# A change to a kernel

A Trainium2 kernel in Tile for eight cores. Each change is traced through the code before it is run; then its result is given, and at the end why.

## The inputs

From the reference program:

~~~python
D_MODEL = 1024
BATCH = 1
SEQ = 1024
DEPTH = 1
FOX_HEADS = 8
FOX_HEAD_DIM = 64
FOX_WIDTH = FOX_HEADS * FOX_HEAD_DIM
Q_BLOCK = 128
RWKV_HEADS = 8
RWKV_HEAD_DIM = 64
RWKV_WIDTH = RWKV_HEADS * RWKV_HEAD_DIM
DECAY_LORA = 64
AAA_LORA = 64
GATE_LORA = 128
LN_X_EPS = 64e-5
N_BRANCHES = 2
SHIFT_WIDTH = 3 * RWKV_WIDTH + DECAY_LORA + AAA_LORA + GATE_LORA
IN_SPLITS = [FOX_WIDTH, 2 * FOX_WIDTH, 3 * FOX_WIDTH, 3 * FOX_WIDTH + FOX_HEADS,
             3 * FOX_WIDTH + FOX_HEADS + SHIFT_WIDTH]
D_IN = 3 * FOX_WIDTH + FOX_HEADS + SHIFT_WIDTH + N_BRANCHES * D_MODEL
RWKV_SPLITS = [RWKV_WIDTH, 2 * RWKV_WIDTH, 3 * RWKV_WIDTH, 3 * RWKV_WIDTH + DECAY_LORA,
               3 * RWKV_WIDTH + DECAY_LORA + AAA_LORA]
N_GROUPS = 4
EXPERTS_PER_GROUP = 8
N_EXPERTS = N_GROUPS * EXPERTS_PER_GROUP
TOP_K = 2
D_EXPERT = 512
MOE_BLOCK = 128
NORM_EPS = 1e-6
kernel_name = 'fox_rwkv7_hmoe_adaln_block'
~~~

The reference program's inputs, by name, type and shape, before any split over the cores:

~~~text
x: bfloat16 [1, 1024, 1024]
c: bfloat16 [1, 1024]
ada_w: bfloat16 [1, 1024, 6144]
ada_b: bfloat16 [1, 6144]
norm1_g: bfloat16 [1, 1024]
w_in: bfloat16 [1, 1024, 5384]
fox_forget_b: bfloat16 [1, 8]
shift_mu: bfloat16 [1, 1792]
rwkv_w0: bfloat16 [1, 512]
rwkv_w2: bfloat16 [1, 64, 512]
rwkv_a0: bfloat16 [1, 512]
rwkv_a2: bfloat16 [1, 64, 512]
rwkv_g2: bfloat16 [1, 128, 512]
rwkv_k_k: bfloat16 [1, 512]
rwkv_k_a: bfloat16 [1, 512]
rwkv_r_k: bfloat16 [1, 8, 64]
ln_x_g: bfloat16 [1, 512]
ln_x_b: bfloat16 [1, 512]
w_out_fox: bfloat16 [1, 512, 1024]
w_out_rwkv: bfloat16 [1, 512, 1024]
w_o: bfloat16 [1, 1024, 1024]
norm2_g: bfloat16 [1, 1024]
router_group_w: bfloat16 [1, 1024, 4]
router_group_b: bfloat16 [1, 4]
router_expert_w: bfloat16 [1, 1024, 32]
router_expert_b: bfloat16 [1, 32]
exp_w1: bfloat16 [1, 32, 1024, 512]
exp_w3: bfloat16 [1, 32, 1024, 512]
exp_w2: bfloat16 [1, 32, 512, 1024]
final_g: bfloat16 [1024]
~~~

## The kernel

This version passes the check below. Parts that the changes do not touch are left out, as marked.

~~~python
import ml_dtypes
import numpy as np
from concourse import mybir, bass
from concourse.libnrt import TRN2_NUM_CORES_PER_NODE, PhysicalAddress, logical_to_physical_core_id
from concourse.replica_groups import get_dma_mask_from_physical
F32 = mybir.dt.float32
BF = mybir.dt.bfloat16
F16 = mybir.dt.float16
I32 = mybir.dt.int32
U32 = mybir.dt.uint32
A = mybir.ActivationFunctionType
O = mybir.AluOpType
AX = mybir.AxisListType
RG = [list(range(8))]
AXES = ("core_a", "core_b", "hbm")
DBG = False
DBG_NAMES = []
def input_shard_spec():
    return {
        "fox_forget_b": (None, AXES),
        "rwkv_w0": (None, AXES),
        "rwkv_a0": (None, AXES),
# ... lines 23 to 28 left out
        "rwkv_a2": (None, None, AXES),
        "rwkv_g2": (None, None, AXES),
        "exp_w1": (None, AXES, None, None),
        "exp_w3": (None, AXES, None, None),
        "exp_w2": (None, AXES, None, None),
    }
_SZ = {F32: 4, BF: 2, F16: 2, I32: 4, U32: 4}
class Arena:
    def __init__(self, pool, lo, hi):
        self.pool, self.lo, self.hi, self.cur, self.top = pool, lo, hi, lo, lo
    def t(self, shape, dt, name):
        n = _SZ[dt]
        for s in shape[1:]:
            n *= s
        n = (n + 31) // 32 * 32
        off = self.cur
        self.cur += n
        self.top = max(self.top, self.cur)
        assert self.cur <= self.hi, (name, self.cur, self.hi)
        return self.pool.tile(list(shape), dt, name=name, offset=off)
    def reset(self, to=None):
        self.cur = self.lo if to is None else to
def _consts():
    i = np.arange(128)
    s, t = i[:, None], i[None, :]
    parts = {}
    parts["mstrict"] = (s < t)
    parts["mincl"] = (s <= t)
    for k in range(7):
        d = 1 << k
        parts["lm%d" % k] = (s // (2 * d) == t // (2 * d)) & ((s // d) % 2 == 1) & ((t // d) % 2 == 0)
    parts["causal"] = np.where(t <= s, 0.0, -1e30)
    parts["iota"] = np.broadcast_to(t, (128, 128))
    names = list(parts)
    return names, np.concatenate([np.asarray(parts[n], np.float32) for n in names], axis=1).astype(ml_dtypes.bfloat16)
def kernel(tc, ins, outs):
    nc = tc.nc
    pid = nc.partition_id()
    V, S, G, T = nc.vector, nc.scalar, nc.gpsimd, nc.tensor
    cnames, carr = _consts()
    ctab = nc.inline_tensor(carr)
    idtab = nc.inline_tensor(np.eye(128, dtype=np.float32))
    notfirst = nc.inline_tensor(np.array([[0.0]] + [[1.0]] * 7, np.float32))
    tokid = np.zeros((128, 17), np.float32)
    tokid[:, 0:16:2] = np.arange(8)[None, :] * 128
    tokid[:, 1:16:2] = np.arange(128)[:, None] + 1
    tokid[:, 16] = 1024 + np.arange(128)
    ttab = nc.inline_tensor(tokid)
    H2d = nc.dram_tensor("h2_all", [1024, 1024], BF)
    modd = nc.dram_tensor("mod_rows", [48, 128], F32)
    Yd = [nc.dram_tensor("y_mine%d" % h, [1152, 512], BF) for h in range(2)]
    def dump(name, tile_ap, shape):
        if DBG:
            d = nc.dram_tensor("dbg_" + name, list(shape), tile_ap.dtype)
            DBG_NAMES.append("dbg_" + name)
            idx = tuple(slice(None) for _ in shape)
            nc.sync.dma_start(out=d[idx], in_=tile_ap)
    w_in = ins["w_in"][0]
    wk = w_in.rearrange("(k p) c -> p k c", p=128)
    K = 1024
    with tc.sbuf_pool(name="sb", bufs=1) as pool, tc.psum_pool(name="psp", bufs=8) as pp:
        P = Arena(pool, 0, 54 * K + 512)
        EX = Arena(pool, 111 * K, 207 * K)
        Gr = Arena(pool, 54 * K + 512, 86 * K + 512)
        R1 = Arena(pool, 86 * K + 512, 135 * K)
        R2 = Arena(pool, 135 * K, 207 * K + 512)
        LGa = Arena(pool, 135 * K, 143 * K)
        FX = Arena(pool, 143 * K, 155 * K)
        FX2 = FX
        R2.cur = 155 * K
        def ps(shape, dt=F32, name="ps", tag="ps"):
            return pp.tile(list(shape), dt, name=name, tag=tag, bufs={"ps": 4, "fx": 3, "gt": 1}[tag])
        ET = mybir.EngineType
        cT = P.t([128, 8], BF, "cT")
        nc.sync.dma_start(out=cT[:], in_=ins["c"][0].rearrange("(k p) -> p k", p=128))
        ident = P.t([128, 128], F32, "ident")
        nc.scalar.dma_start(out=ident[:], in_=idtab[:, :])
        adaw = ins["ada_w"][0].rearrange("(k p) c -> p k c", p=128)
        adaA = Gr.t([128, 8, 2, 128], BF, "adaA")
        for j, m in enumerate((1, 0)):
            nc.sync.dma_start(out=adaA[:, :, m, :], in_=adaw[:, :, bass.ds(pid * 128 + m * 1024, 128)])
        adab = P.t([128, 6], BF, "adab")
        nc.scalar.dma_start(out=adab[:], in_=ins["ada_b"][0].rearrange("(m r p) -> p r m", p=128, r=8)[:, bass.ds(pid, 1), :])
        n1g = P.t([128, 8], BF, "n1g")
        nc.scalar.dma_start(out=n1g[:], in_=ins["norm1_g"][0].rearrange("(k p) -> p k", p=128))
        Wraw = R1.t([128, 8, 642], BF, "Wraw")
        for c0, sl in ((64, bass.ds(pid * 64 + 2056, 64)), (0, bass.ds(pid * 64 + 1544, 64))):
            nc.sync.dma_start(out=Wraw[:, :, c0:c0 + 64], in_=wk[:, :, sl])
        xst = [Gr.t([128, 1024], BF, "xst%d" % i) for i in range(8)]
        xin = ins["x"][0]
        def load_x(i):
            nc.sync.dma_start(out=xst[i][:], in_=xin[i * 128:(i + 1) * 128, :])
        load_x(0)
        adaB = Gr.t([128, 8, 4, 128], BF, "adaB")
        prm = P.t([16, 128], BF, "prm")
        V.memset(prm[:], 0.0)
        nf = P.t([128, 1], F32, "nf")
        cst = P.t([128, carr.shape[1]], BF, "cst")
        C = {n: cst[:, i * 128:(i + 1) * 128] for i, n in enumerate(cnames)}
# ... lines 128 to 134 left out
        rbias = P.t([128, 36], BF, "rbias")
        tid = P.t([128, 17], F32, "tid")
        mu = ins["shift_mu"]
        rows = [mu[0:1, bass.ds(pid * 64, 64)], mu[0:1, bass.ds(pid * 64 + 512, 64)], mu[0:1, bass.ds(pid * 64 + 1024, 64)],
                ins["rwkv_w0"][0:1, :], ins["rwkv_a0"][0:1, :], ins["rwkv_k_k"][0:1, :], ins["rwkv_k_a"][0:1, :],
                ins["rwkv_r_k"][0, 0:1, :]]
        for i, r in enumerate(rows):
            nc.gpsimd.dma_start(out=prm[i:i + 1, 0:64], in_=r)
        nc.gpsimd.dma_start(out=prm[8:10, :], in_=mu[0:1, 1536:1792].rearrange("o (a b) -> (o a) b", a=2))
        nc.gpsimd.dma_start(out=nf[:], in_=notfirst[bass.ds(pid, 1), 0:1].to_broadcast([128, 1]))
        def small_loads():
            for i in range(1, 8):
                load_x(i)
            nc.sync.dma_start(out=Wraw[:, :, 128:192], in_=wk[:, :, bass.ds(pid * 64 + 2568, 64)])
            nc.sync.dma_start(out=Wraw[:, :, 386:642], in_=wk[:, :, 3080:3336])
            nc.sync.dma_start(out=cst[:], in_=ctab[:, :])
            for c0, sl in ((320, bass.ds(pid * 64 + 1024, 64)), (192, bass.ds(pid * 64, 64)), (256, bass.ds(pid * 64 + 512, 64))):
                nc.sync.dma_start(out=Wraw[:, :, c0:c0 + 64], in_=wk[:, :, sl])
            nc.sync.dma_start(out=Wraw[:, :, 384:385], in_=wk[:, :, bass.ds(pid + 1536, 1)])
            nc.sync.dma_start(out=w2s[0:64, :], in_=ins["rwkv_w2"][0])
            nc.sync.dma_start(out=w2s[64:128, :], in_=ins["rwkv_a2"][0])
            for m in range(4):
                nc.sync.dma_start(out=adaB[:, :, m, :], in_=adaw[:, :, bass.ds(pid * 128 + (m + 2) * 1024, 128)])
            nc.sync.dma_start(out=n2g[:], in_=ins["norm2_g"][0].rearrange("(k p) -> p k", p=128))
            nc.sync.dma_start(out=fb[:], in_=ins["fox_forget_b"][0:1, :].to_broadcast([128, 1]))
            nc.sync.dma_start(out=g2s[:], in_=ins["rwkv_g2"][0])
            nc.sync.dma_start(out=lgr[:], in_=ins["ln_x_g"][0:1, :].to_broadcast([128, 64]))
            nc.sync.dma_start(out=lbr[:], in_=ins["ln_x_b"][0:1, :].to_broadcast([128, 64]))
            nc.sync.dma_start(out=rw[:, :, 0:4], in_=ins["router_group_w"][0].rearrange("(k p) c -> p k c", p=128))
            nc.sync.dma_start(out=rw[:, :, 4:36], in_=ins["router_expert_w"][0].rearrange("(k p) c -> p k c", p=128))
            nc.sync.dma_start(out=rbias[:, 0:4], in_=ins["router_group_b"][0:1, :].to_broadcast([128, 4]))
            nc.sync.dma_start(out=rbias[:, 4:36], in_=ins["router_expert_b"][0:1, :].to_broadcast([128, 32]))
            nc.sync.dma_start(out=tid[:], in_=ttab[:, :])
        identb = P.t([128, 128], BF, "identb")
        identh = P.t([128, 128], F16, "identh")
        mhalf = P.t([128, 8], F32, "mhalf")
        V.memset(mhalf[:], -0.5)
        ones = P.t([128, 128], F32, "ones")
        V.memset(ones[:], 1.0)
        xt_off = R1.cur
        xTp = R1.t([128, 64 + 8192], BF, "xTp")
        V.memset(xTp[:, 0:64], 0.0)
# ... lines 177 to 183 left out
        WW = [Whi, Wlo]
        vw_off = R1.cur
        VW = R1.t([128, 8, 2, 65], BF, "VW")
        rsh = R1.t([128, 512], F32, "rsh")
        junk = FX.t([128, 1024], BF, "junk")
        FX.reset()
        def bcast(dst, col, terms, n):
            for c in range(n):
                for q in range(terms):
                    T.matmul(dst(c), col(c, q), identb[:], start=q == 0, stop=q == terms - 1)
        def split(dst, src, tmp):
            n = dst.shape[2]
            V.tensor_copy(dst[:, :, 0], src)
            for q in range(1, n):
                V.tensor_tensor(tmp, src if q == 1 else tmp, dst[:, :, q - 1], O.subtract)
                V.tensor_copy(dst[:, :, q], tmp)
        def proj_hj(j, hook=None):
            o = ps([128, 512], name="pj")
            for k in range(8):
                if k == 4 and hook:
                    hook()
                for q in range(2):
                    for h in range(2):
                        T.matmul(o[64 * h:64 * h + 64, :], WW[q][:, k, 64 * j:64 * j + 64], xT[:, k, h * 512:(h + 1) * 512],
                                 start=k == 0 and q == 0, stop=k == 7 and q == 1)
            return o
        pb_off = R2.cur
        tmpA = [R2.t([128, 512], F32, "tmpA%d" % i) for i in range(2)]
        qt = [R2.t([128, 520], F32, "qt%d" % i) for i in range(2)]
        tmpB = R2.t([128, 512], F32, "tmpB")
        rkv = [R2.t([128, 512], F32, "rkv%d" % j) for j in range(3)]
        rr, kx, vv = rkv
        kk_off = R2.cur
        qk = R2.t([128, 1024], F32, "qk")
        kk = R2.t([128, 512], F32, "kk")
        def mix_a(j, o, m):
            q, t = qt[j % 2], tmpA[j % 2]
            V.tensor_tensor(q[:, 1:513], o[:], rsh[:], O.mult)
            V.tensor_copy(q[0:64, 0:1], nbias[0:64, j:j + 1])
            V.tensor_copy(q[64:128, 0:1], q[0:64, 512:513])
            S.activation(t[:], q[:, 0:512], A.Identity, scale=pc[m], bias=bias[:, j:j + 1])
        def mix_b(j, om):
            V.scalar_tensor_tensor(rkv[j][:], qt[j % 2][:, 1:513], pc[om], tmpA[j % 2][:], O.mult, O.add)
        def tok_sum(dst, src, tag="fx"):
            pst = [ps([128, 4], name="pst%d" % h, tag=tag) for h in range(2)]
            for c in range(4):
                for h in range(2):
                    T.matmul(pst[h][:, c:c + 1], src[64 * h:64 * h + 64, c * 128:(c + 1) * 128], ones[64 * h:64 * h + 64, 0:1], start=True, stop=True)
            for h in range(2):
                V.tensor_copy(dst[:, 4 * h:4 * h + 4], pst[h][:])
# ... lines 234 to 236 left out
        def modpart(w, lo, n, nm, gated=()):
# ... lines 238 to 241 left out
            mine = P.t([128, n], F32, "mine" + nm)
            V.tensor_reduce(mine[:], pm[:, 0:n, :], AX.X, O.add)
            V.tensor_tensor(mine[:], mine[:], adab[:, lo:lo + n], O.add)
            for g in gated:
# ... lines 246 to 252 left out
        mincl = P.t([128, 128], F32, "mincl")
        H2 = [slice(0, 64), slice(64, 128)]
        FL = []
        def fill(n=1):
            for _ in range(n):
                if FL:
                    FL.pop(0)()
        man = tc.manual_schedule(engines={ET.PE, ET.DVE, ET.Activation, ET.Pool})
        man.__enter__()
        if True:
            csf = P.t([128, 8], F32, "csf")
# ... lines 264 to 288 left out
            def xload(i):
                tp = ps([128, 8, 128], BF, "tp")
                for k in range(8):
                    T.transpose(tp[:, k, :], xst[i][:, k * 128:(k + 1) * 128], identb[:])
                V.tensor_copy(xT[:, :, i * 128:(i + 1) * 128], tp[:])
                S.activation(junk[:], xst[i][:], A.Square, accum_out=ss[:, i:i + 1])
# ... lines 295 to 302 left out
            for k in range(8):
                if k in (0, 3, 6):
                    S.activation(Whi[:, k, 0:128], Wraw[:, k, 0:128], A.Identity, scale=gs1[:, k:k + 1])
                else:
                    G.tensor_scalar(Whi[:, k, 0:128], Wraw[:, k, 0:128], gs1[:, k:k + 1], None, O.mult)
                V.scalar_tensor_tensor(Wlo[:, k, 0:128], Wraw[:, k, 0:128], gs1[:, k:k + 1], Whi[:, k, 0:128], O.mult, O.subtract)
                if k % 2 == 1:
                    xload(4 + k // 2)
            def scale_w(hi, lo, c0, c1, eng):
                n = c1 - c0
                f = qk[:, 0:8 * n].rearrange("p (k c) -> p k c", k=8)
                G.tensor_tensor(f, Wraw[:, :, c0:c1], gs1[:].unsqueeze(2).to_broadcast([128, 8, n]), O.mult)
                if eng is S:
                    S.copy(hi, f)
                else:
                    G.tensor_copy(hi, f)
                G.tensor_tensor(lo, f, hi, O.subtract)
# ... lines 320 to 334 left out
            split(rsq, rstd[:], tm8[:])
            V.tensor_reduce(bias[:], pb[:], AX.X, O.add)
            nbias = P.t([128, 4], F32, "nbias")
            V.tensor_scalar(nbias[:], bias[:], -1.0, None, O.mult)
# ... lines 339 to 341 left out
            for h in range(2):
                pr = ps([128, 4, 128], name="pr", tag="fx")
                bcast(lambda c: pr[:, c, :], lambda c, q: rsq[:, 4 * h + c, q:q + 1].to_broadcast([128, 128]), 3, 4)
                S.copy(rsb[:, h * 512:(h + 1) * 512], pr[:].rearrange("p c t -> p (c t)"))
                prs.append(pr)
# ... lines 347 to 349 left out
            yo = FX2.t([128, 8, 129], F32, "yo")
            hts_off = P.cur
            hTs = P.t([128, 2, 8, 129], BF, "hTs")
            for k in range(8):
# ... lines 354 to 364 left out
            def pst_mm():
                for h in range(2):
                    pst.append(ps([128, 4], name="pst%d" % h, tag="fx"))
                for c in range(4):
                    for h in range(2):
                        T.matmul(pst[h][:, c:c + 1], tmpB[H2[h], c * 128:(c + 1) * 128], ones[H2[h], 0:1], start=True, stop=True)
            xl = FX2.t([128, 2, 128], F32, "xl")
            LM = [P.t([128, 2, 128], BF, "LM%d" % j) for j in range(2)]
            def lora_mix(j, n):
                V.tensor_scalar(xl[:, j, :], plw[:, j, 0:128], pc[n], None, O.mult)
                V.tensor_scalar(xl[:, j, 0:1], xl[:, j, 0:1], nf[:], None, O.mult)
                V.scalar_tensor_tensor(xl[:, j, :], plw[:, j, 1:129], pc["1" + n], xl[:, j, :], O.mult, O.add)
            def lora_hi(j):
                S.copy(LM[j][:, 0, :], xl[:, j, :])
            def lora_lo(j):
                V.tensor_tensor(LM[j][:, 1, :], xl[:, j, :], LM[j][:, 0, :], O.subtract)
# ... lines 381 to 394 left out
            LG = [LGa.t([128, 8, 2, 128], BF, "LG%d" % j) for j in range(2)]
# ... lines 396 to 421 left out
            VH = P.t([128, 8, 2, 64], BF, "VH")
            def vproj_mm(lo, n):
                pv = ps([128, 3, 2, 65], name="pv", tag="fx")
                for i in range(n):
                    for k in range(8):
                        T.matmul(pv[:, i], xT[:, k, (lo + i) * 128:(lo + i + 1) * 128], VW[:, k], start=k == 0, stop=k == 7)
                return pv
            vlo = pool.tile([128, 8, 65], F32, name="vlo", offset=R1.lo + 47328)
            def vproj_ev(lo, n, pv):
                S.copy(vf[:, lo:lo + n, :], pv[:, 0:n, 0, :])
                S.copy(vlo[:, lo:lo + n, :], pv[:, 0:n, 1, :])
            def vproj_end():
                G.tensor_tensor(vf[:], vf[:], vlo[:], O.add)
                G.tensor_tensor(vf[:], vf[:], rstd[:].unsqueeze(2).to_broadcast([128, 8, 65]), O.mult)
                G.tensor_tensor(vf[:], vf[:], vbb[:].unsqueeze(1).to_broadcast([128, 8, 65]), O.add)
                G.tensor_copy(z, vf[:, :, 64])
            pv0 = vproj_mm(0, 3)
            def lora2(lhs, pr):
                o = ps([128, 512], name="l2")
                for q in range(2):
                    for h in range(2):
                        T.matmul(o[64 * h:64 * h + 64, :], lhs, LG[0][pr, 4 * h:4 * h + 4, q, :], start=q == 0, stop=q == 1)
                return o
# ... lines 445 to 456 left out
            EH = float(np.exp(-0.5)) * 0.5
# ... lines 458 to 463 left out
            AR = R2.t([128, 4, 2, 128], F32, "AR")
# ... lines 465 to 480 left out
            def elementwise(c2):
                hs = slice(c2 * 256, c2 * 256 + 256)
                c4 = slice(2 * c2, 2 * c2 + 2)
                V.scalar_tensor_tensor(bt[:, hs], bt[:, hs], 0.5, iP[:, hs], O.mult, O.mult)
                V.scalar_tensor_tensor(AR[:, c4, 0, 1:128], v4(kk)[:, c4, 1:128], -1.0, v4(Pp)[:, c4, 0:127], O.mult, O.mult)
                V.tensor_scalar(AR[:, c4, 0, 0], v4(kk)[:, c4, 0], -1.0, None, O.mult)
                V.tensor_tensor(AR[:, c4, 1, :], v4(rr)[:, c4], v4(Pp)[:, c4], O.mult)
                V.tensor_tensor(kt[:, hs], kx[:, hs], iP[:, hs], O.mult)
# ... lines 489 to 504 left out
                        def u(h=h, k0=k0):
                            if k0 == 0:
                                st[h] = ps([128, 512], name="pqkj", tag="gt")
                            for k in (k0, k0 + 1):
                                for q in range(2):
                                    T.matmul(st[h][:], WW[q][:, k, 192:320], xT[:, k, h * 512:(h + 1) * 512], start=k == 0 and q == 0, stop=k == 7 and q == 1)
                            if k0 == 6:
                                V.tensor_tensor(qk[:, h * 512:(h + 1) * 512], st[h][:], rsb[:, h * 512:(h + 1) * 512], O.mult)
# ... lines 513 to 516 left out
            def load_gate(g4):
                Gr.cur = Gr.lo + 8 * K * (g4 % 2)
                w = Gr.t([128, 8, 512], BF, "wgt%d" % g4)
                if g4 < 2:
                    V.tensor_copy(w[:, 0, 0:1], LG[0][:, 0, 0, 0:1])
                nc.sync.dma_start(out=w[:], in_=wk[:, :, 3336 + 512 * g4:3848 + 512 * g4])
                wgt.append(w)
# ... lines 524 to 532 left out
            TM = [TMa[:, c] for c in range(8)]
# ... lines 534 to 537 left out
            RHS = [R1.t([128, 4, 128], F32, "RHS%d" % h) for h in range(2)]
# ... lines 539 to 548 left out
            QA = P.t([128, 1024], BF, "QA")
            KA = P.t([128, 1024], BF, "KA")
            KB = P.t([64, 1024], BF, "KB")
            tot = P.t([128, 8], F32, "tot")
            pre = P.t([128, 8], F32, "pre")
            def u_cum():
                pcu = ps([128, 2, 8], name="pcu", tag="fx")
                T.matmul(pcu[:, 0, :], mincl[:], lf, start=True, stop=True)
                T.matmul(pcu[:, 1, :], ones[:], lf, start=True, stop=True)
                V.memset(tot[:], 0.0)
                V.tensor_copy(tot[:, 1:8], pcu[:, 1, 0:7])
                V.tensor_tensor_scan(pre[:], ones[:, 0:8], tot[:], 0.0, O.mult, O.add)
                V.tensor_tensor(cum[:], pcu[:, 0, :], pre[:], O.add)
                V.tensor_scalar(cum[:], cum[:], -8.0, None, O.mult)
                split(cuq, cum[:], tm8[:])
            def u_ncb(h):
                pr = ps([128, 4, 128], name="prc", tag="fx")
                bcast(lambda c: pr[:, c, :], lambda c, q: cuq[:, 4 * h + c, q:q + 1].to_broadcast([128, 128]), 3, 4)
                S.copy(ncb[:, h * 512:(h + 1) * 512], pr[:].rearrange("p c t -> p (c t)"))
                G.tensor_tensor(ncd[:, 4 * h:4 * h + 4, :], ncb[:, h * 512:(h + 1) * 512].rearrange("p (c t) -> p c t", c=4), C["causal"].unsqueeze(1).to_broadcast([128, 4, 128]), O.add)
            def u_qka():
                G.tensor_scalar(qk[:], qk[:], bias[:, 3:4], None, O.add)
                G.tensor_copy(QA[0:64, :], qk[0:64, :])
                G.tensor_copy(KA[64:128, :], qk[64:128, :])
                G.tensor_tensor(QA[64:128, :], qk[0:64, :], QA[0:64, :], O.subtract)
            def u_qkb():
                G.tensor_tensor(KB[:], qk[64:128, :], KA[64:128, :], O.subtract)
                G.tensor_copy(KA[0:64, :], KA[64:128, :])
            plk = ps([128, 2, 4, 64], name="plk", tag="fx")
            def plk_mm(c):
                for h in range(2):
                    T.matmul(plk[:, h, c, :], CMt[4 * h + c][:, 2, :], TM[4 * h + c][:, 2, :], start=True, stop=True)
# ... lines 581 to 664 left out
            QT = R2.t([128, 4, 128], F32, "QT")
# ... lines 666 to 671 left out
            OT = R2.t([128, 8, 128], F32, "OT")
            OF = R2.t([128, 8, 64], F32, "OF")
# ... lines 674 to 677 left out
            def u_gg():
                pg = ps([128, 8, 64], name="pgg", tag="fx")
                for i in range(8):
                    for q in range(2):
                        T.matmul(pg[:, i, :], LG[1][:, i, q, :], g2s[:], start=q == 0, stop=q == 1)
                S.copy(gg[:], pg[:])
                tok_sum(bst, tmpB)
            def u_gb():
                G.tensor_tensor(gB[:], TMa[:, :, 2, :], bst[:].unsqueeze(2).to_broadcast([128, 8, 64]), O.mult)
                G.tensor_tensor(gB[:], gB[:], bcv(lbr[:], 8), O.add)
                G.tensor_tensor(gB[:], gB[:], gg[:], O.mult)
                G.tensor_tensor(gg[:], gg[:], bcv(lgr[:], 8), O.mult)
            def u_vh():
                G.tensor_copy(VH[:, :, 0, :], vf[:, :, 0:64])
                G.tensor_tensor(VH[:, :, 1, :], vf[:, :, 0:64], VH[:, :, 0, :], O.subtract)
# ... lines 693 to 736 left out
            WU = [R1.t([128, 4, 128], F32, "WU%d" % h) for h in range(2)]
# ... lines 738 to 759 left out
            Pb = [pool.tile([128, 1024], BF, name="Pb%d" % i, offset=pb_off + 2 * K * i) for i in range(2)]
            PT = [pool.tile([128, 8, 128], BF, name="PT%d" % i, offset=pb_off + 4 * K + 2 * K * i) for i in range(2)]
            mx = P.t([128, 8, 4], F32, "mx")
            rs = P.t([128, 8, 2], F32, "rs")
            def foxA(i):
# ... lines 765 to 768 left out
                for b in range((n + 511) // 512):
# ... lines 770 to 773 left out
                    lim = min(b * 512 + w, i * 128)
                    for lo, hi, c_ in ((b * 512, lim, ncb[:, b * 512:lim]), (max(lim, b * 512), b * 512 + w, ncd[:, i, :])):
                        if hi > lo:
                            V.tensor_tensor_reduce(out=sx[:, lo:hi], in0=o[:, lo - b * 512:hi - b * 512], in1=c_, scale=-0.125, scalar=init,
                                                   op0=O.add, op1=O.min, accum_out=mx[:, i, b + (2 if hi > i * 128 else 0):b + (3 if hi > i * 128 else 1)])
                            init = mx[:, i, b + (2 if hi > i * 128 else 0):b + (3 if hi > i * 128 else 1)]
                S.activation(pbx[:, 0:n], sx[:, 0:n], A.Exp, bias=init, scale=-1.0, accum_out=rs[:, i, 0:1])
            def foxB(i):
                pbx, ptx = Pb[i % 2], PT[i % 2]
                tp = ps([128, 8, 128], BF, "tpp")
                for k in range(i + 1):
                    T.transpose(tp[:, k, :], pbx[:, k * 128:(k + 1) * 128], identb[:])
                V.reciprocal(rs[:, i, 1:2], rs[:, i, 0:1])
                S.copy(ptx[:, 0:i + 1, :], tp[:, 0:i + 1, :])
            def foxC(i):
                ptx = PT[i % 2]
                po = ps([128, 2, 64], name="po")
                for k in range(i + 1):
                    T.matmul(po[:], ptx[:, k, :], VH[:, k], start=k == 0, stop=k == i)
                S.activation(OF[:, i, :], po[:, 0, :], A.Identity, scale=rs[:, i, 1:2])
                V.scalar_tensor_tensor(OT[:, i, bass.ds(fcol, 64)], po[:, 1, :], rs[:, i, 1:2], OF[:, i, :], O.mult, O.add)
            fox = []
            blocks = [7, 6, 5, 4, 3, 2, 1, 0]
# ... lines 797 to 807 left out
            def drive(c):
                o = pgs[H2[(c + 1) // 4], c, :]
                T.matmul(o, TM[c][:, 0, :], WU[c // 4][:, c % 4, 64:128], start=True, stop=False)
                T.matmul(o, TM[c][:, 1, :], TM[c][:, 2, :], start=False, stop=True)
            def g0(op, lo, hi):
                V.tensor_tensor(G0[op, lo:hi, :], pgs[op, lo:hi, :], Pend[op, lo:hi].unsqueeze(2).to_broadcast([64, hi - lo, 64]), O.mult)
            def nmat(h):
                for c in range(4):
                    T.matmul(pn[H2[h], c, :], WU[h][:, c, 0:64], TM[4 * h + c][:, 0, :], start=True, stop=True)
                V.tensor_tensor(Nm[H2[h]], pn[H2[h]], ident[H2[h], H2[h]].unsqueeze(1).to_broadcast([64, 4, 64]), O.add)
            def qmat(h):
                pq = ps([128, 4, 128], name="pq", tag="fx")
                for c in range(4):
                    T.matmul(pq[H2[h], c, :], WU[h][:, c, 0:64], CMt[4 * h + c][:, 1, :], start=True, stop=True)
                V.tensor_tensor(QT[H2[h]], pq[H2[h]], AR[H2[h], :, 1, :], O.add)
            for c in range(3):
# ... lines 824 to 829 left out
            def readout(c):
                h = c // 4
                T.matmul(pY[:, c, :], CMt[c][:, 1, :], WU[h][:, c % 4, 64:128], start=True, stop=False)
                T.matmul(pY[:, c, :], CMt[c][:, 3, :], TM[c][:, 2, :], start=False, stop=c == 0)
                if c > 0:
                    T.matmul(pY[:, c, :], QT[H2[h], c % 4, :], St[H2[h], c, :], start=False, stop=True)
            def step(c):
                op = H2[(c + 1) // 4]
                pch = ps([128, 64], name="pch", tag="fx")
                T.matmul(pch[op, :], Nm[H2[c // 4], c % 4, :], St[H2[c // 4], c, :], start=True, stop=True)
                V.scalar_tensor_tensor(St[op, c + 1, :], pch[op, :], Pend[op, c:c + 1], G0[op, c, :], O.mult, O.add)
            def gn1(lo, hi):
                n = hi - lo
                py = pY[:, lo:hi, :]
                y_, q_, sl = Yt[:, lo:hi, :], Ys[:, lo:hi, :], slice(lo, hi)
                V.tensor_reduce(yst[:, 0, sl], py, AX.X, O.add)
                V.tensor_scalar(yst[:, 0, sl], yst[:, 0, sl], 1.0 / 64, None, O.mult)
                V.tensor_tensor(y_, py, yst[:, 0, sl].unsqueeze(2).to_broadcast([128, n, 64]), O.subtract)
                S.activation(q_, y_, A.Square)
                V.tensor_reduce(yst[:, 1, sl], q_, AX.X, O.add)
                V.tensor_scalar(yst[:, 1, sl], yst[:, 1, sl], 1.0 / 64, 64e-5, O.mult, O.add)
                G.tensor_tensor(yst[:, 2, sl], yst[:, 1, sl], mhalf[:, sl], O.pow)
            def gn2(lo, hi):
                for c in range(lo, hi):
                    V.scalar_tensor_tensor(Yt[:, c, :], Yt[:, c, :], yst[:, 2, c:c + 1], gg[:, c, :], O.mult, O.mult)
                V.tensor_tensor(OT[:, lo:hi, bass.ds(rcol, 64)], Yt[:, lo:hi, :], gB[:, lo:hi, :], O.add)
            step(1)
            drive(3)
# ... lines 858 to 882 left out
            for u in gu[:9]:
                u()
            Gr.reset(Gr.lo + 16 * K)
            wrk = Gr.t([128, 4, 1024], BF, "wrk")
            wfx = Gr.t([128, 4, 1024], BF, "wfx")
            wfr = ins["w_out_fox"][0]
            nc.sync.dma_start(out=wrk[:], in_=ins["w_out_rwkv"][0].rearrange("(k p) d -> p k d", p=128))
# ... lines 890 to 892 left out
            xo = P.t([128, 1024], BF, "xo")
            nc.sync.dma_start(out=xo[:], in_=xin[bass.ds(pid * 128, 128), :])
            xog = pool.tile([128, 1024], F32, name="xog", offset=R1.lo + 12 * K)
            G.tensor_tensor(xog[:], rowt["gs2"][:], xo[:], O.mult)
            G.tensor_tensor(rowt["gs2"][:], rowt["gs2"][:], rowt["gt1"][:], O.mult)
            Gr.reset()
            wo = [Gr.t([128, 4, 1024], BF, "wo0"), pool.tile([128, 4, 1024], BF, name="wo1", offset=180 * K)]
            for i in range(2):
                nc.sync.dma_start(out=wo[i][:], in_=ins["w_o"][0, 512 * i:512 * i + 512, :].rearrange("(k p) d -> p k d", p=128))
            man = tc.manual_schedule(engines={ET.PE, ET.DVE, ET.Activation})
            man.__enter__()
            SND = pool.tile([128, 8, 2, 128], BF, name="SND", offset=qa_off)
            for h in range(2):
# ... lines 906 to 910 left out
            for u in gu[9:]:
                u()
        R1.reset(R1.lo + 18 * K)
        RCV = R1.t([128, 9, 2, 128], BF, "RCV")
        lows, highs = RCV[0:64, 1:9], RCV[64:128, 0:8]
        with tc.collective(replica_groups=RG, shared_outs=[lows, highs], sems=1) as cc:
            (recv,) = cc.sems
            inc = 0
            for hf, dst in ((slice(0, 64), lows), (slice(64, 128), highs)):
                inc += cc.remote_dma_broadcast_einops(dst.rearrange("p r q t -> p r (q t)"), SND[hf].rearrange("p r q t -> p r (q t)"), remote_sem=recv, rearrange="R p S f -> S p R f")
            cc.wait_inc(recv, inc, acquire=[lows, highs])
# ... lines 922 to 927 left out
        def load_expert(e, parts, after):
            for w_, n in ((w1s[e], "exp_w1"), (w3s[e], "exp_w3"), (w2e[e], "exp_w2")):
                if n[-1] in parts:
                    V.tensor_copy(w_[:, 0, 0:1], after)
                    nc.sync.dma_start(out=w_[:], in_=ins[n][0, e].rearrange("(k p) f -> p k f", p=128))
        load_expert(0, "132", RCV[:, 1, 0, 0:1])
        load_expert(1, "132", RCV[:, 1, 0, 0:1])
        load_expert(2, "13", RCV[:, 1, 0, 0:1])
        R1.reset()
        mgf = R1.t([128, 8, 128], F32, "mgf")
        mtmp = R1.t([128, 8, 128], F32, "mtmp")
# ... lines 939 to 941 left out
        for d4 in range(2):
# ... lines 943 to 946 left out
            for m in range(4):
                dd = slice((d4 * 4 + m) * 128, (d4 * 4 + m + 1) * 128)
                for i in range(4):
                    for q in range(2):
                        T.matmul(prw[:, m, :], wrk[:, i, dd], RCV[:, 2 * i + 1, q, :], start=i == 0 and q == 0, stop=i == 3 and q == 1)
            for m in range(4):
                dd = slice((d4 * 4 + m) * 128, (d4 * 4 + m + 1) * 128)
                for i in range(4):
                    for q in range(2):
                        T.matmul(pf[:, m, :], wfx[:, i, dd], RCV[:, (2 * i + 2) % 8, q, :], start=i == 0 and q == 0, stop=i == 3 and q == 1)
        for d4 in range(2):
            ds_ = slice(d4 * 4, d4 * 4 + 4)
            V.tensor_tensor(mtmp[:, ds_], prs[d4][:], gates[:, 8 + d4 * 4:12 + d4 * 4], O.mult)
            V.tensor_tensor(mgf[:, ds_], pfs[d4][:], gates[:, d4 * 4:d4 * 4 + 4], O.mult)
# ... lines 961 to 963 left out
            for h in range(2):
                for q in range(2):
                    for k in range(d4 * 4, d4 * 4 + 4):
                        T.matmul(pxo[h][:], mgs[:, q, k, :], wo[k // 4][:, k % 4, h * 512:(h + 1) * 512], start=k == 0 and q == 0, stop=k == 7 and q == 1)
        Gr.reset(Gr.lo + 16 * K)
        x1 = Gr.t([128, 1024], F32, "x1")
        jk = Gr.t([128, 512], BF, "jk")
        fgr = Gr.t([128, 1024], BF, "fgr")
        gx = Gr.cur
        xg = Gr.t([128, 1024], F32, "xg")
        R1.reset()
        xgs = R1.t([128, 2, 1024], BF, "xgs")
        xTs = R1.t([128, 8, 2, 128], BF, "xTs")
        R1.reset(R1.lo + 16 * K)
        s2 = P.t([128, 4], F32, "s2")
        plg = ps([128, 36], name="plg", tag="gt")
        hss = [slice(h * 512, (h + 1) * 512) for h in range(2)]
        tpx = [ps([128, 4, 2, 128], BF, "tpx", tag="fx") for h in range(2)]
        for h in range(2):
# ... lines 983 to 992 left out
        for h in range(2):
            if h == 0:
                S.copy(xTs[:, 0:4, 0, :], tpx[0][:, :, 0, :])
                V.tensor_copy(xTs[:, 0:4, 1, :], tpx[0][:, :, 1, :])
            else:
                V.tensor_copy(xTs[:, 4:8, 0, :], tpx[1][:, :, 0, :])
                V.tensor_copy(xTs[:, 4:8, 1, :], tpx[1][:, :, 1, :])
# ... lines 1000 to 1006 left out
        G.tensor_tensor(s2[:, 3:4], s2[:, 2:3], mhalf[:, 0:1], O.pow)
        lg = R1.t([128, 36], F32, "lg")
        V.scalar_tensor_tensor(lg[:], plg[:], s2[:, 3:4], rb2[:], O.mult, O.add)
        dump("lg", lg[:], (128, 36))
        sm = R1.t([128, 16], F32, "sm")
        e4 = R1.t([128, 4], F32, "e4")
        el = R1.t([128, 4, 8], F32, "el")
        oh = R1.t([128, 2, 32], F32, "oh")
        V.tensor_reduce(sm[:, 0:1], lg[:, 0:4], AX.X, O.max)
        V.tensor_scalar(sm[:, 1:2], sm[:, 0:1], -1.0, None, O.mult)
        S.activation(e4[:], lg[:, 0:4], A.Exp, bias=sm[:, 1:2], accum_out=sm[:, 2:3])
        h2m = R1.t([128, 1024], BF, "h2m")
        S.activation(xg[:, 0:512], xg[:, 0:512], A.Identity, scale=s2[:, 3:4])
        G.tensor_tensor(h2m[:, 0:512], xg[:, 0:512], rowt["sh2"][:, 0:512], O.add)
        S.activation(xg[:, 512:1024], xg[:, 512:1024], A.Identity, scale=s2[:, 3:4])
        G.tensor_tensor(h2m[:, 512:1024], xg[:, 512:1024], rowt["sh2"][:, 512:1024], O.add)
        m4 = R1.t([128, 4], F32, "m4")
        V.tensor_scalar(m4[:], lg[:, 0:4], sm[:, 0:1], -1e30, O.is_lt, O.mult)
        V.tensor_tensor(el[:], lg[:, 4:36].rearrange("p (g e) -> p g e", g=4), m4[:].unsqueeze(2).to_broadcast([128, 4, 8]), O.add)
        elf = el[:].rearrange("p g e -> p (g e)")
        V.tensor_reduce(sm[:, 4:5], elf, AX.X, O.max)
        V.tensor_scalar(oh[:, 0, :], elf, sm[:, 4:5], None, O.is_equal)
        V.scalar_tensor_tensor(oh[:, 1, :], oh[:, 0, :], -1e30, elf, O.mult, O.add)
        V.tensor_reduce(sm[:, 5:6], oh[:, 1, :], AX.X, O.max)
        V.tensor_scalar(oh[:, 1, :], oh[:, 1, :], sm[:, 5:6], None, O.is_equal)
        V.tensor_tensor(sm[:, 6:7], sm[:, 5:6], sm[:, 4:5], O.subtract)
        S.activation(sm[:, 7:8], sm[:, 6:7], A.Exp)
        V.reciprocal(sm[:, 3:4], sm[:, 2:3])
        V.tensor_scalar(sm[:, 8:9], sm[:, 7:8], 1.0, None, O.add)
        V.reciprocal(sm[:, 9:10], sm[:, 8:9])
        V.tensor_tensor(sm[:, 10:11], sm[:, 9:10], sm[:, 3:4], O.mult)
        V.tensor_tensor(sm[:, 11:12], sm[:, 10:11], sm[:, 7:8], O.mult)
        Wt = R1.t([128, 32], F32, "Wt")
        V.tensor_scalar(Wt[:], oh[:, 0, :], sm[:, 10:11], None, O.mult)
        V.scalar_tensor_tensor(Wt[:], oh[:, 1, :], sm[:, 11:12], Wt[:], O.mult, O.add)
        dump("Wt", Wt[:], (128, 32))
        man.__exit__(None, None, None)
        WA = P.t([128, 8, 32], F32, "WA")
        with tc.collective(replica_groups=RG, shared_outs=[WA[:], H2d[:, :]], sems=2) as cc:
            r1, r2 = cc.sems
            i1 = cc.remote_dma_broadcast_einops(WA[:], Wt[:], remote_sem=r1, repeat="R p f -> S p R f")
            i2 = cc.remote_dma_broadcast_einops(H2d[:, :], h2m[:], remote_sem=r2, repeat="R p f -> S (R p) f")
            cc.wait_inc(r1, i1, acquire=[WA[:]])
            cc.wait_inc(r2, i2, acquire=[H2d[:, :]])
        R1.reset()
        my = R1.t([128, 8, 4], F32, "my")
        V.tensor_copy(my[:], WA[:, :, bass.ds(pid * 4, 4)])
        msk = R1.t([128, 8, 4], F32, "msk")
        V.tensor_scalar(msk[:], my[:], 0.0, None, O.not_equal)
        mf = msk[:].rearrange("p a b -> p (a b)")
        prk = ps([128, 2, 32], name="prk")
        T.matmul(prk[:, 0, :], mincl[:], mf, start=True, stop=True)
        T.matmul(prk[:, 1, :], ones[:], mf, start=True, stop=True)
        rk = R1.t([128, 8, 4], F32, "rk")
        tt = R1.t([128, 9, 4], F32, "tt")
        V.memset(tt[:, 0, :], 0.0)
        for e in range(4):
            V.tensor_tensor_scan(tt[:, 1:9, e], ones[:, 0:8], prk[:, 1, :].rearrange("p (a b) -> p a b", b=4)[:, :, e], 0.0, O.mult, O.add)
        V.tensor_tensor(rk[:], prk[:, 0, :].rearrange("p (a b) -> p a b", b=4), tt[:, 0:8, :], O.add)
        slot = R1.t([128, 8, 4], F32, "slot")
        V.tensor_tensor(slot[:], rk[:], msk[:], O.mult)
        V.tensor_scalar(slot[:], slot[:], -1.0, None, O.add)
        cmx = R1.t([128, 1], F32, "cmx")
        V.tensor_reduce(cmx[:], tt[:, 8, :], AX.X, O.max)
        thr = R1.t([1, 8], F32, "thr")
        nex = R1.t([1, 1], F32, "nex")
        nexi = R1.t([1, 1], I32, "nexi")
        V.tensor_scalar(thr[:], C["iota"][0:1, 1:9], 128.0, cmx[0:1, :], O.mult, O.is_lt)
        V.tensor_reduce(nex[:], thr[:], AX.X, O.add)
        V.tensor_copy(nexi[:], nex[:])
        nextra = nc.values_load(nexi[:], min_val=0, max_val=7)
        tw = R1.t([128, 8, 4, 4], BF, "tw")
        V.tensor_copy(tw[:, :, :, 0:2], tid[:, 0:16].rearrange("p (a b) -> p a b", b=2).unsqueeze(2).to_broadcast([128, 8, 4, 2]))
        V.tensor_copy(tw[:, :, :, 2], my[:])
        V.tensor_tensor(tw[:, :, :, 3], my[:], tw[:, :, :, 2], O.subtract)
        oneh = R1.t([128, 2, 8, 128], BF, "oneh")
        Xi = [R1.t([128, 1024], BF, "Xi%d" % i) for i in range(4)]
        xi = [R1.t([128, 8, 128], BF, "xi%d" % i) for i in range(2)]
        act = [R1.t([128, 4, 128], BF, "act%d" % i) for i in range(2)]
        Gr.cur = gx
        sg = Gr.t([128, 4, 128], F32, "sg")
        OE = [R1.t([128, 2, 512], BF, "OE%d" % i) for i in range(2)]
        sidx = R1.t([128, 4, 4], F32, "sidx")
        gidx = R1.t([128, 2, 4], U32, "gidx")
        wsl = R1.t([128, 4], F32, "wsl")
        emp = R1.t([128, 4], F32, "emp")
        def moe_block(first):
            for e in range(4):
                for i in range(8):
                    V.tensor_scalar(oneh[:, e % 2, i, :], C["iota"], slot[:, i, e:e + 1], None, O.is_equal)
                pid_ = ps([128, 4], name="pid")
                for i in range(8):
                    T.matmul(pid_[:], oneh[:, e % 2, i, :], tw[:, i, e, :], start=i == 0, stop=i == 7)
                ee = slice(e, e + 1)
                V.tensor_copy(sidx[:, e, :], pid_[:])
                V.tensor_tensor(sidx[:, e, 0:1], sidx[:, e, 0:1], sidx[:, e, 1:2], O.add)
                V.tensor_scalar(gidx[:, 0, ee], sidx[:, e, 0:1], -1.0, 0.0, O.add, O.max)
                V.tensor_scalar(emp[:, ee], sidx[:, e, 0:1], 0.0, tid[:, 16:17], O.is_equal, O.mult)
                V.scalar_tensor_tensor(gidx[:, 1, ee], gidx[:, 0, ee], 1.0, emp[:, ee], O.mult, O.add)
                V.tensor_tensor(wsl[:, ee], sidx[:, e, 2:3], sidx[:, e, 3:4], O.add)
                G.indirect_dma_start(out=Xi[e][:], out_offset=None, in_=H2d[:, :], in_offset=bass.IndirectOffsetOnAxis(ap=gidx[:, 0, ee], axis=0))
            if first:
                V.tensor_copy(fgr[:, 0:1], Xi[3][:, 0:1])
                nc.sync.dma_start(out=fgr[:], in_=ins["final_g"][:].unsqueeze(0).to_broadcast([128, 1024]))
                load_expert(2, "2", Xi[3][:, 0:1])
                load_expert(3, "132", Xi[3][:, 0:1])
            for e in range(4):
                ee = slice(e, e + 1)
                x_ = xi[e % 2]
                tp = ps([128, 8, 128], BF, "tpe", tag="fx")
                for k in range(8):
                    T.transpose(tp[:, k, :], Xi[e][:, k * 128:(k + 1) * 128], identb[:])
                V.tensor_copy(x_[:], tp[:])
                p1_ = ps([128, 4, 128], name="pe1")
                p3_ = ps([128, 4, 128], name="pe3")
                for po_, w_ in ((p1_, w1s[e]), (p3_, w3s[e])):
                    for f in range(4):
                        for k in range(8):
                            T.matmul(po_[:, f, :], w_[:, k, f * 128:(f + 1) * 128], x_[:, k, :], start=k == 0, stop=k == 7)
                ac = act[e % 2]
                S.activation(sg[:], p1_[:], A.Tanh, scale=0.5)
                V.scalar_tensor_tensor(sg[:], sg[:], 1.0, p1_[:], O.add, O.mult)
                V.scalar_tensor_tensor(ac[:], sg[:], 0.5, p3_[:], O.mult, O.mult)
                for d2 in range(2):
                    pw_ = ps([128, 512], name="pew")
                    for f in range(4):
                        T.matmul(pw_[:], ac[:, f, :], w2e[e][:, f, d2 * 512:(d2 + 1) * 512], start=f == 0, stop=f == 3)
                    S.activation(OE[e % 2][:, d2, :], pw_[:], A.Identity, scale=wsl[:, ee])
                    G.indirect_dma_start(out=Yd[d2][:, :], out_offset=bass.IndirectOffsetOnAxis(ap=gidx[:, 1, ee], axis=0), in_=OE[e % 2][:, d2, :], in_offset=None, compute_op=O.add)
        moe_block(True)
        with tc.If(nextra > 0):
            with tc.For_i(0, nextra, 1):
                V.tensor_scalar(slot[:], slot[:], -128.0, None, O.add)
                moe_block(False)
        Gr.reset()
        yrc = [Gr.t([128, 8, 256], BF, "yrc%d" % h) for h in range(4)]
        Gr.cur = gx
        with tc.collective(replica_groups=RG, shared_outs=[y[:] for y in yrc], sems=4) as cc:
            incs = [cc.remote_dma_broadcast_einops(yrc[h][:], Yd[h // 2][0:1024, 256 * (h % 2):256 * (h % 2) + 256], remote_sem=cc.sems[h], rearrange="R (S p) d -> S p R d") for h in range(4)]
            for h in range(4):
                cc.wait_inc(cc.sems[h], incs[h], acquire=[yrc[h][:]])
        x2 = Gr.t([128, 1024], F32, "x2")
        om = Gr.t([128, 1024], BF, "om")
        s4 = P.t([128, 4], F32, "s4")
        with tc.manual_schedule(engines={ET.PE, ET.DVE, ET.Activation}):
            for h in range(4):
                hs = slice(h * 256, (h + 1) * 256)
                py_ = ps([128, 256], name="pys")
                for r in range(8):
                    T.matmul(py_[:], identb[:], yrc[h][:, r, :], start=r == 0, stop=r == 7)
                V.tensor_tensor(x2[:, hs], py_[:], rowt["gt2"][:, hs], O.mult)
                V.tensor_tensor(x2[:, hs], x2[:, hs], x1[:, hs], O.add)
                S.activation(om[:, hs], x2[:, hs], A.Square, accum_out=s4[:, h:h + 1])
                (G if h < 3 else V).tensor_tensor(x2[:, hs], x2[:, hs], fgr[:, hs], O.mult)
            V.tensor_reduce(s2[:, 2:3], s4[:], AX.X, O.add)
            V.tensor_scalar(s2[:, 2:3], s2[:, 2:3], 1.0 / 1024, 1e-6, O.mult, O.add)
            G.tensor_tensor(s2[:, 3:4], s2[:, 2:3], mhalf[:, 0:1], O.pow)
            S.activation(om[:, 0:512], x2[:, 0:512], A.Identity, scale=s2[:, 3:4])
            V.tensor_scalar(om[:, 512:1024], x2[:, 512:1024], s2[:, 3:4], None, O.mult)
        oal = [R1.t([128, 1024], BF, "oal%d" % r) for r in range(1, 8)]
        with tc.collective(replica_groups=RG, shared_outs=[o[:] for o in oal], sems=7) as cc:
            for arm in tc.SwitchCoreId([ET.Pool], n=TRN2_NUM_CORES_PER_NODE):
                rank = arm.logical % 8
                phys0 = logical_to_physical_core_id(arm.logical - rank)
                if rank:
                    to = PhysicalAddress.from_phys(phys0)
                    mask = get_dma_mask_from_physical(arm.pa.phys, phys0)
                    cc.remote_dma(oal[rank - 1][:], om[:], remote_sem=cc.sems[rank - 1], pid=to.pnc, routing_id=to.rid, dma_engine_mask=mask)
                else:
                    cc.wait_entry_barrier(synchronizes=[o[:] for o in oal])
                    for r in range(1, 8):
                        mask = get_dma_mask_from_physical(logical_to_physical_core_id(arm.logical + r), phys0)
                        cc.wait_inc(cc.sems[r - 1], mask.bit_count(), acquire=[oal[r - 1][:]])
        orow = outs[0][0].rearrange("(r p) d -> p r d", p=128)
        with tc.If(pid == 0):
            nc.sync.dma_start(out=orow[:, 0, :], in_=om[:])
            for r in range(1, 8):
                (nc.sync if r < 4 else nc.scalar).dma_start(out=orow[:, r, :], in_=oal[r - 1][:])
        if DBG:
            print("USE P", P.top, "G", Gr.top - Gr.lo, "R1", R1.top - R1.lo, "R2", R2.top - R2.lo)
~~~

## The check

Each version is built for the chip and then run in the instruction-level simulator with its race detector on. The run must end, and the outputs must be finite and agree with the reference within bounds. A version can fail by a data race, a semaphore race, a deadlock, NaN or inf, wrong values, a read of memory that it has not written, or a refusal by the build. The simulator fills memory that was never written with NaN and refuses most reads of bytes that still belong to an earlier tile. Tile gives a tile its slot at its first write; tiles of one tag take their slots in the order in which the code first writes them, while other ready work may be reordered; a deadlock over slots is found when the kernel is built.

## Change 1, to the kernel above

~~~diff
--- before.py
+++ after.py
@@ -71,7 +71,7 @@
     notfirst = nc.inline_tensor(np.array([[0.0]] + [[1.0]] * 7, np.float32))
     tokid = np.zeros((128, 17), np.float32)
     tokid[:, 0:16:2] = np.arange(8)[None, :] * 128
-    tokid[:, 1:16:2] = np.arange(128)[:, None] + 1
+    tokid[:, 1:16:2] = np.arange(128)[:, None]
     tokid[:, 16] = 1024 + np.arange(128)
     ttab = nc.inline_tensor(tokid)
     H2d = nc.dram_tensor("h2_all", [1024, 1024], BF)
@@ -1049,63 +1049,59 @@
             cc.wait_inc(r1, i1, acquire=[WA[:]])
             cc.wait_inc(r2, i2, acquire=[H2d[:, :]])
         R1.reset()
+        tw = R1.t([128, 8, 4, 5], BF, "tw")
+        V.tensor_copy(tw[:, :, :, 0:2], tid[:, 0:16].rearrange("p (a b) -> p a b", b=2).unsqueeze(2).to_broadcast([128, 8, 4, 2]))
+        V.memset(tw[:, :, :, 4], 1.0)
+        tt = R1.t([128, 9, 4], F32, "tt")
+        V.memset(tt[:, 0, :], 0.0)
+        man = tc.manual_schedule(engines={ET.DVE, ET.PE})
+        man.__enter__()
         my = R1.t([128, 8, 4], F32, "my")
         V.tensor_copy(my[:], WA[:, :, bass.ds(pid * 4, 4)])
         msk = R1.t([128, 8, 4], F32, "msk")
         V.tensor_scalar(msk[:], my[:], 0.0, None, O.not_equal)
         mf = msk[:].rearrange("p a b -> p (a b)")
         prk = ps([128, 2, 32], name="prk")
+        T.matmul(prk[:, 1, :], ones[:], mf, start=True, stop=True)
         T.matmul(prk[:, 0, :], mincl[:], mf, start=True, stop=True)
-        T.matmul(prk[:, 1, :], ones[:], mf, start=True, stop=True)
         rk = R1.t([128, 8, 4], F32, "rk")
-        tt = R1.t([128, 9, 4], F32, "tt")
-        V.memset(tt[:, 0, :], 0.0)
         for e in range(4):
             V.tensor_tensor_scan(tt[:, 1:9, e], ones[:, 0:8], prk[:, 1, :].rearrange("p (a b) -> p a b", b=4)[:, :, e], 0.0, O.mult, O.add)
         V.tensor_tensor(rk[:], prk[:, 0, :].rearrange("p (a b) -> p a b", b=4), tt[:, 0:8, :], O.add)
         slot = R1.t([128, 8, 4], F32, "slot")
         V.tensor_tensor(slot[:], rk[:], msk[:], O.mult)
         V.tensor_scalar(slot[:], slot[:], -1.0, None, O.add)
-        cmx = R1.t([128, 1], F32, "cmx")
-        V.tensor_reduce(cmx[:], tt[:, 8, :], AX.X, O.max)
-        thr = R1.t([1, 8], F32, "thr")
-        nex = R1.t([1, 1], F32, "nex")
-        nexi = R1.t([1, 1], I32, "nexi")
-        V.tensor_scalar(thr[:], C["iota"][0:1, 1:9], 128.0, cmx[0:1, :], O.mult, O.is_lt)
-        V.tensor_reduce(nex[:], thr[:], AX.X, O.add)
-        V.tensor_copy(nexi[:], nex[:])
-        nextra = nc.values_load(nexi[:], min_val=0, max_val=7)
-        tw = R1.t([128, 8, 4, 4], BF, "tw")
-        V.tensor_copy(tw[:, :, :, 0:2], tid[:, 0:16].rearrange("p (a b) -> p a b", b=2).unsqueeze(2).to_broadcast([128, 8, 4, 2]))
         V.tensor_copy(tw[:, :, :, 2], my[:])
         V.tensor_tensor(tw[:, :, :, 3], my[:], tw[:, :, :, 2], O.subtract)
-        oneh = R1.t([128, 2, 8, 128], BF, "oneh")
+        oneh = R1.t([128, 4, 8, 128], BF, "oneh")
         Xi = [R1.t([128, 1024], BF, "Xi%d" % i) for i in range(4)]
         xi = [R1.t([128, 8, 128], BF, "xi%d" % i) for i in range(2)]
         act = [R1.t([128, 4, 128], BF, "act%d" % i) for i in range(2)]
         Gr.cur = gx
         sg = Gr.t([128, 4, 128], F32, "sg")
         OE = [R1.t([128, 2, 512], BF, "OE%d" % i) for i in range(2)]
-        sidx = R1.t([128, 4, 4], F32, "sidx")
         gidx = R1.t([128, 2, 4], U32, "gidx")
         wsl = R1.t([128, 4], F32, "wsl")
         emp = R1.t([128, 4], F32, "emp")
         def moe_block(first):
-            for e in range(4):
+            psl = ps([128, 4, 5], name="psl")
+            for e in (0, 2, 1, 3):
+                eng = G if e == 2 else V
                 for i in range(8):
-                    V.tensor_scalar(oneh[:, e % 2, i, :], C["iota"], slot[:, i, e:e + 1], None, O.is_equal)
-                pid_ = ps([128, 4], name="pid")
-                for i in range(8):
-                    T.matmul(pid_[:], oneh[:, e % 2, i, :], tw[:, i, e, :], start=i == 0, stop=i == 7)
-                ee = slice(e, e + 1)
-                V.tensor_copy(sidx[:, e, :], pid_[:])
-                V.tensor_tensor(sidx[:, e, 0:1], sidx[:, e, 0:1], sidx[:, e, 1:2], O.add)
-                V.tensor_scalar(gidx[:, 0, ee], sidx[:, e, 0:1], -1.0, 0.0, O.add, O.max)
-                V.tensor_scalar(emp[:, ee], sidx[:, e, 0:1], 0.0, tid[:, 16:17], O.is_equal, O.mult)
-                V.scalar_tensor_tensor(gidx[:, 1, ee], gidx[:, 0, ee], 1.0, emp[:, ee], O.mult, O.add)
-                V.tensor_tensor(wsl[:, ee], sidx[:, e, 2:3], sidx[:, e, 3:4], O.add)
-                G.indirect_dma_start(out=Xi[e][:], out_offset=None, in_=H2d[:, :], in_offset=bass.IndirectOffsetOnAxis(ap=gidx[:, 0, ee], axis=0))
+                    eng.tensor_scalar(oneh[:, e, i, :], C["iota"], slot[:, i, e:e + 1], None, O.is_equal)
+                if e == 2:
+                    continue
+                for f in ((1, 2) if e == 1 else (e,)):
+                    for i in range(8):
+                        T.matmul(psl[:, f, :], oneh[:, f, i, :], tw[:, i, f, :], start=i == 0, stop=i == 7)
+                    V.tensor_scalar(gidx[:, 0, f:f + 1], psl[:, f, 0:1], psl[:, f, 1:2], None, O.add)
+                    G.indirect_dma_start(out=Xi[f][:], out_offset=None, in_=H2d[:, :], in_offset=bass.IndirectOffsetOnAxis(ap=gidx[:, 0, f:f + 1], axis=0))
+            V.tensor_scalar(emp[:], psl[:, :, 4], 0.0, tid[:, 16:17], O.is_equal, O.mult)
+            V.tensor_tensor(gidx[:, 1, :], gidx[:, 0, :], emp[:], O.add)
+            V.tensor_copy(wsl[:], psl[:, :, 2])
+            V.tensor_tensor(wsl[:], wsl[:], psl[:, :, 3], O.add)
             if first:
+                man.__exit__(None, None, None)
                 V.tensor_copy(fgr[:, 0:1], Xi[3][:, 0:1])
                 nc.sync.dma_start(out=fgr[:], in_=ins["final_g"][:].unsqueeze(0).to_broadcast([128, 1024]))
                 load_expert(2, "2", Xi[3][:, 0:1])
@@ -1134,6 +1130,15 @@
                     S.activation(OE[e % 2][:, d2, :], pw_[:], A.Identity, scale=wsl[:, ee])
                     G.indirect_dma_start(out=Yd[d2][:, :], out_offset=bass.IndirectOffsetOnAxis(ap=gidx[:, 1, ee], axis=0), in_=OE[e % 2][:, d2, :], in_offset=None, compute_op=O.add)
         moe_block(True)
+        cmx = R1.t([128, 1], F32, "cmx")
+        V.tensor_reduce(cmx[:], tt[:, 8, :], AX.X, O.max)
+        thr = R1.t([1, 8], F32, "thr")
+        nex = R1.t([1, 1], F32, "nex")
+        nexi = R1.t([1, 1], I32, "nexi")
+        V.tensor_scalar(thr[:], C["iota"][0:1, 1:9], 128.0, cmx[0:1, :], O.mult, O.is_lt)
+        V.tensor_reduce(nex[:], thr[:], AX.X, O.add)
+        V.tensor_copy(nexi[:], nex[:])
+        nextra = nc.values_load(nexi[:], min_val=0, max_val=7)
         with tc.If(nextra > 0):
             with tc.For_i(0, nextra, 1):
                 V.tensor_scalar(slot[:], slot[:], -128.0, None, O.add)
~~~

### Trace

1. The hunks, in order.
 - `tokid`: the odd columns lose their `+ 1`.
 - After `R1.reset()`: `tw` grows to [128, 8, 4, 5] with a column of ones; `tw` and `tt` move first in arena R1.
 - `manual_schedule` for DVE and PE is entered there.
 - The two `prk` matmuls swap (tag "ps").
 - `cmx`, `thr`, `nex`, `nexi` and `values_load` move behind `moe_block(True)`.
 - `oneh` goes from 2 to 4 experts; `sidx` goes.
 - In `moe_block`, one PSUM tile `psl` [128, 4, 5] replaces four `pid`. The expert order is 0, 2, 1, 3, and Pool builds expert 2's one-hot. `gidx`, `emp` and `wsl` come straight from `psl`.
 - The manual schedule ends inside `if first:`.

2. `tokid`. Do the indices still hold? Columns 0 and 1 of `tw` carry 128·i and p, at most 896 and 127, all exact in bf16. A filled slot picks one token, so `psl[:, f, 0:1]` plus `psl[:, f, 1:2]` is 128·i + p, from 0 to 1023. An empty slot gives 0 + 0 = 0, where the old code reached 0 by `-1.0` and `max 0.0`. Token 0 and empty now share index 0, so emptiness needs another sign. Column 4, written by `V.memset(tw[:, :, :, 4], 1.0)`, supplies the count: 1 for filled, 0 for empty. `emp` is then 0 or 1024 + p, and `gidx[:, 1, :]` lands within the 1152 rows of `Yd`. The arithmetic closes.

3. `prk`. The matmul into `prk[:, 1, :]` now comes first. Both are complete single-matmul groups at separate columns of a bank. The second `start` clears bits only, not the finished data, as the Trainium skill's PSUM page states. This closes.

4. `psl` groups. Order: f = 0 (8 matmuls, start at i = 0, stop at i = 7), then f = 1, f = 2, f = 3. Each group closes before the next opens, so no `start` cuts a partial sum. The DVE read of `psl[:, 0, 0:1]` shares a bank with the PE writes for f = 1, but both are accesses to one tracked tile, and same-bank pairs on two engines are serialized. The four columns each of 0, 1, 2, 3 and 4 are all written before `emp` and `wsl` read them.

5. Operands. `V.tensor_scalar(gidx..., psl[:, f, 0:1], psl[:, f, 1:2], None, O.add)` has one tensor input and one pointer scalar from PSUM. The PSUM page limits tensor inputs to one and says that pointer scalars do not count. `wsl` takes one PSUM input in each of its two instructions. Pool's one-hot reads `C["iota"]` and `slot` and writes `oneh`, all SBUF, so Pool does not touch PSUM. Its slice `oneh[:, 2]` is written before the f = 2 matmuls read it, and that dependence is tracked.

6. Space. Does the doubled `oneh` stay clear of other tiles? R1 begins at 86·1024 + 512 = 88576 and its own limit is 135 K, so the arena's assert is far off. But `EX = Arena(pool, 111 * K, 207 * K)` begins at 113664, which is 25088 bytes into R1.
 - Before: `my`, `msk`, `rk`, `slot` 512; `tt` 160; the four small tiles 128; `tw` 256; `oneh` 4096; `Xi` 8192; `xi` 4096; `act` 2048; `OE` 4096; `sidx` 64; `gidx`, `wsl`, `emp` 96. The end is 23744, which is 1344 bytes below EX.
 - After, in order: `tw` 320, `tt` to 480, `my` to 608, `msk` to 736, `rk` to 864, `slot` to 992, `oneh` to 9184, `Xi` to 17376, `xi` to 21472, `act` to 23520, `OE[0]` to 25568, `OE[1]` to 27616, `gidx` to 27648, `wsl` to 27680, `emp` to 27712.
 The boundary 25088 falls inside `OE[0]`. All of `gidx`, `wsl` and `emp` lies inside EX, 2528 to 2624 bytes past its start.

7. What lives at the start of EX? The allocation of `w1s`, `w3s` and `w2e` is in left-out lines. Their sizes follow from the printed use: w1 and w3 are [128, 8, 512] bf16, 8 K each, and w2 is [128, 4, 1024] bf16, 8 K. Four experts make 12 tiles, 96 K, exactly 207 K − 111 K. The early loads are experts 0 and 1 whole and two tiles of expert 2, that is 8 tiles or 64 K. The four late ones make 32 K, which in sequence is 175 K to 207 K and covers `wo1` at 180 K, a reason for loading them late. So an early weight at 111 K fits the printed lines, though its name is not printed.

8. Is the weight at 111 K finished when `gidx` is first written? `load_expert(0, "132", RCV[:, 1, 0, 0:1])` writes early weights before the router. Their readers are the expert matmuls `T.matmul(po_[:, f, :], w_[:, k, ...], x_[:, k, :] ...)` or `w2e[e]`, inside `moe_block(True)` and again in the `For_i`. `gidx` is first written at f = 0, before any of them. Its slot needs the release of the weight tile. That release waits for the expert matmul, which waits for `x_`, then `Xi[e]`, then the indirect DMA that takes `gidx[:, 0, f:f + 1]`. The chain returns to `gidx`: a cycle.

9. Does the other placement escape? If a late weight lay at 111 K, its first write would be `V.tensor_copy(w_[:, 0, 0:1], after)`, which would wait for `gidx` to be released. `gidx[:, 1, ee]` serves the scatter of every expert and the loop's second `moe_block`, which also reads that weight. That is a cycle too. `OE[0]` has the same problem on its own: it is first written in the e = 0 trip, while the loop still reads the weights later.

10. Remaining places. `tw` and `tt` are first written before the manual region, and the source `tid` is an old tile. `man.__exit__` runs only for `first`, once. `cmx` reads `tt[:, 8, :]`, which the scans wrote. Slots of tag "ps" (4): `prk` and `psl` end before `pe1`, `pe3` and `pew` exhaust the tag. `oal` after 27840 ends at 42176, below 49664, and its overlap with EX comes after the last expert read. These close.

11. Weighing. The index, PSUM and operand changes hold. The fault is the 4096 bytes added to `oneh`, which push `OE[0]`, `gidx`, `wsl` and `emp` over the expert weights. The first tile to meet it is `gidx`, on every schedule, and waiting for the slot closes a cycle that the build should find. The residual doubt is the unprinted placement in EX, and whether the overlap might be reported as a read of another tile's bytes instead. The forecast is a deadlock over slots.

Verdict before the run: it deadlocks (chance of passing: 9 in 100).

### Result

The version deadlocked.

~~~text
concourse.bass_interp.DeadlockException: Deadlock detected!
Tile cmx_2928 (needed by I-2929, InstTensorReduce from kernel.py::1134) is waiting for a slot of tag 'offset=116288 bytes=32 bufs=1 align_bytes=32' of pool 'sb' (bufs=1); live tiles on the bytes of that tag's free slots: w1s0_2094.
Tile gidx_2441 (needed by I-2461, InstTensorScalarPtr from kernel.py::1097) is waiting for a slot of tag 'offset=116192 bytes=32 bufs=1 align_bytes=32' of pool 'sb' (bufs=1); live tiles on the bytes of that tag's free slots: w1s0_2094.
If tiles on the same bytes must be live at the same time, give one of them other bytes, for example with offset= or a larger ring window.
Core 0, ins I-2464, InstDMACopy from kernel.py::1098 deadlocked waiting for instruction I-2461, InstTensorScalarPtr from kernel.py::1097 to complete in instruction I-2464
Core 0, ins I-2473, InstTensorScalarPtr from kernel.py::1091 deadlocked waiting for instruction I-2461, InstTensorScalarPtr from kernel.py::1097 to start in instruction I-2473
Core 0, ins I-2474, InstTensorScalarPtr from kernel.py::1091 deadlocked waiting for instruction I-2473, InstTensorScalarPtr from kernel.py::1091 to start in instruction I-2474
Core 0, ins I-2475, InstTensorScalarPtr from kernel.py::1091 deadlocked waiting for instruction I-2474, InstTensorScalarPtr from kernel.py::1091 to start in instruction I-2475
Core 0, ins I-2481, I
~~~

## Trying a fix

Steps 6 to 8 found this. `gidx_2441` at offset 116192 is 88576 + 27616, held by `w1s0_2094`: the doubled `oneh` is the line at fault. `cmx_2928` at 116288 shows the same overrun behind `emp`. The cut message does not reach `OE[0]`. A repair must return at least 2752 bytes.

~~~diff
--- before.py
+++ after.py
@@ -1080,5 +1080,5 @@
         Gr.cur = gx
         sg = Gr.t([128, 4, 128], F32, "sg")
-        OE = [R1.t([128, 2, 512], BF, "OE%d" % i) for i in range(2)]
+        OE = [Gr.t([128, 2, 512], BF, "OE%d" % i) for i in range(2)]
         gidx = R1.t([128, 2, 4], U32, "gidx")
         wsl = R1.t([128, 4], F32, "wsl")
~~~

Without `OE`, `gidx` starts at R1 byte 23520 and `nexi` ends at 23744, below 25088, and `oal` starts where it did in the passing kernel. In Gr, `OE` takes bytes 25600 to 29696 of 32768, over `xg`, already consumed, and under `x2` and `om`, written only after the blocks. A left-out tile there is unlikely. The remaining risk is a fault that the deadlock hid, such as Pool's `is_equal` or the mixed dtypes, but the trace found none. Chance of passing: 83 in 100.

The patched version passed the check.

The run confirms that moving `OE` into Gr ends the deadlock, with no second fault in the check; the patched version was not run on a chip. The patch cures the fault and keeps all four one-hots in `oneh`. That no left-out tile is live under `OE` was a guess, which the pass supports. `xg` covers only the half of `OE` below Gr byte 27648; the rest, `OE[1]`, lies over bytes of `wfx`, whose printed readers come before the expert blocks. The limit of R1, 135 K, still lets a later growth past 25088 bytes escape the assert.

## Why change 1 failed

The rule comes from the message: two tiles on the same bytes cannot both be live, and a wait for the older one closes a cycle when any use of the older one needs the newer one. The weight's readers need rows gathered through `gidx`. For `cmx` the cycle is similar: the `For_i` reads the weights, and its count `nextra` comes from `cmx`. In the passing kernel the last small tile ended at R1 byte 23744, 1344 bytes below EX, and that margin protected these names.

On a chip. The build stops while the instructions are being ordered, so no program exists and nothing reaches a chip.

The trace in hindsight. Steps 6 and 8 decided it, by the byte sum and the gather cycle. Step 7 rested on left-out lines for which weight sits at 111 K; the message names `w1s0`, so the early case of step 8 holds and that of step 9 does not arise. Step 10 is false for `cmx`: it ends "These close", yet `cmx` lies at 27712, 2624 bytes into EX, and the message lists it as waiting. For the same reason step 11 goes too far with "The first tile to meet it is `gidx`, on every schedule": the first write of `cmx` needs only `tt`, which the scans finish before `gidx`. The second cycle that step 9 names, on `OE[0]` at 23520 to 25568, is not in the printed message and is not run alone; in the patched version `OE` spans bytes 25600 to 29696 of Gr, clear of EX.

To carry over. When a tile grows in a fixed-offset arena, add up every later offset against the starts of other arenas on the same bytes, since an arena's own limit need not show the overlap. For each tile pushed over, ask whether any use of the old tile depends on it.
